# A change to a kernel

A Trainium2 kernel in raw Bass. Each change is traced through the code before it is run; then its result is given, and at the end why.

## The inputs

From the reference program:

~~~python
D_MODEL = 2048
BATCH = 1
SEQ = 256
DEPTH = 2
CHUNK = 64
N_EVEN = (DEPTH + 1) // 2
N_ODD = DEPTH // 2
DN_ALPHA = (2 * DEPTH) ** 0.25
DN_BETA = (8 * DEPTH) ** -0.25
LN_EPS = 1e-5
A_WIDTH = D_MODEL // 2
A_HEAD = 64
A_HEADS = A_WIDTH // A_HEAD
A_DECAY_LORA = 64
A_ICL_LORA = 64
A_GATE_LORA = 160
A_SIZES = (A_WIDTH, A_WIDTH, A_WIDTH, A_DECAY_LORA, A_ICL_LORA, A_GATE_LORA)
A_COLS = sum(A_SIZES)
A_GN_EPS = 64e-5
B_WIDTH = D_MODEL // 2
B_BLOCKS = 16
B_BLOCK = B_WIDTH // B_BLOCKS
B_CONV = 4
B_C = 8.0
B_COLS = 2 * B_WIDTH
EVEN_COLS = A_COLS + B_COLS
C_HEADS = 16
C_HEAD_DIM = 128
C_Q_RANK = 512
C_KV_RANK = 256
IDX_HEADS = 16
IDX_DIM = 64
TOPK_MAX = 256
Q_BLOCK = 128
ODD_SIZES = (C_Q_RANK, C_KV_RANK, IDX_DIM, IDX_HEADS)
ODD_COLS = sum(ODD_SIZES)
REL_BUCKETS = 32
REL_MAX_DIST = 128
D_FF = 5632
FFN_CONV = 3
PLE_DIM = 256
HEAD_DIM = 128
BLOCK = 128
WINDOW = 128
RMS_EPS = 1e-6
NEG_INF = -1e30
SWA_HEADS = 8
SWA_KV_HEADS = 2
MLA_HEADS = 4
MLA_V_DIM = 128
def setup_inputs(seed=0):
    out = dict(first_inputs(seed))
    for name, value in second_inputs(seed + 1).items():
        if name != "x":
            out[name + "_2"] = value
    return out
def setup_inputs(seed=0):
    import zlib
    import numpy as np
    out = dict(_drawn_inputs(seed))
    spreads = {}
    factors = {'rel_bias': 3.522,
     'ffn_conv_b': 5.077,
     'a_w2': 8.0,
     'a_a0': 6.912,
     'a_k_k': 8.0,
     'a_k_a': 8.0,
     'a_gn_g': 8.0,
     'a_gn_b': 8.0,
     'b_conv_b': 3.688,
     'b_b_r': 8.0,
     'b_b_i': 8.0,
     'c_q_norm': 8.0,
     'c_kv_norm': 8.0,
     'c_kidx_g': 8.0,
     'c_kidx_b': 8.0,
     'norm_g_2': 4.74,
     'swa_sink_2': 8.0,
     'mla_q_norm_2': 8.0,
     'mla_kv_norm_2': 8.0,
     'diff_subln_2': 8.0,
     'final_norm_2': 2.863}
    for name, (base, spread) in spreads.items():
        noise = np.random.default_rng([zlib.crc32(name.encode()), seed]).standard_normal(out[name].shape)
        drawn = base * np.exp(spread * noise) if base else spread * noise
        out[name] = __import__('jax').numpy.asarray(drawn.astype(out[name].dtype))
    for name, factor in factors.items():
        out[name] = (out[name] * factor).astype(out[name].dtype)
    return out
~~~

## The kernel

This version passes the check below. Parts that the changes do not touch are left out, as marked.

~~~python
from contextlib import ExitStack
import numpy as np
import concourse.bass as bass
from concourse import mybir
T = 256
P = 128
D = 2048
DT = D // P
DFF = 5632
FT = DFF // P
DEPTH = 2
# ... lines 12 to 24 stand in the diff
CHOSEN = -3.3e38
E_HALF = float(np.exp(-0.5))
VECS = [("ln1_g", 32), ("ln1_b", 32), ("ln2_g", 32), ("ln2_b", 32),
        ("cw0", 4 * FT), ("cw1", 4 * FT), ("cw2", 4 * FT), ("cb", 4 * FT),
        ("mu", 27), ("w0", 8), ("a0", 8), ("kk", 8), ("ka", 8), ("rk", 8), ("gng", 8), ("gnb", 8),
        ("bw0", 8), ("bw1", 8), ("bw2", 8), ("bw3", 8), ("bb", 8), ("br", 8), ("bi", 8), ("lam", 8),
        ("cqn", 4), ("ckvn", 2), ("kig", 1), ("kib", 1),
        ("ng", 32), ("fn", 16), ("mqn", 6), ("mkvn", 4), ("sub", 2), ("sink", 16), ("dlam", 512),
        ("inv", 1), ("rsign", 1), ("eps", 1), ("eps_rms", 1)]
MATS = [("ident", 128), ("ones", 128), ("bones", 128), ("rswap", 128),
        ("mask", 2 * 64), ("lmask", 6 * 64), ("twice", 64), ("onehot", 384), ("sel", 32), ("selt", 128), ("rest", 160)]
def columns(parts):
    at, n = {}, 0
    for name, width in parts:
        at[name] = n
        n += width
    return at, n
VCOL, NVEC = columns(VECS)
MCOL, NMAT = columns(MATS)
WEIGHTS = [
    ("ea", 9, 4096), ("bd", 1, 2048), ("eb", 2, 4096), ("lwa", 1, 1024), ("ec", 11, 4096),
    ("ev_out", 8, 4096),
    ("pq0", 1, 1536), ("up0", FT, 4096), ("down0", 32, FC * 256), ("pp0", 1, 2560), ("pg0", 8, 4096),
    ("od_in", 4, 4096), ("qidx", 1, 4096), ("uq", 2, 4096), ("uk", 1, 4096), ("uv", 1, 4096),
    ("od_out", 8, 4096),
    ("pq1", 1, 1536), ("up1", FT, 4096), ("down1", 32, FC * 256), ("pp1", 1, 2560), ("pg1", 8, 4096),
    ("in20", 6, 4096), ("muq0", 1, 2304), ("mukv0", 1, 2048), ("ib0", 17, 4096), ("out20", 8, 4096),
    ("in21", 6, 4096), ("muq1", 1, 2304), ("mukv1", 1, 2048), ("ib1", 17, 4096), ("out21", 8, 4096),
]
UNITS = {"ea": (9, 1), "eb": (2, 1), "ec": (11, 1), "ev_out": (8, 1), "up0": (FT, 1), "down0": (8, 4), "pq0": (3, 0), "pp0": (5, 0), "pg0": (8, 1),
         "od_in": (4, 1), "uq": (8, 0), "uk": (16, 0), "qidx": (4, 0), "od_out": (8, 1),
         "up1": (FT, 1), "down1": (8, 4), "pq1": (3, 0), "pp1": (5, 0), "pg1": (8, 1),
         "in20": (6, 1), "ib0": (17, 1), "out20": (8, 1),
         "in21": (6, 1), "ib1": (17, 1), "out21": (8, 1)}
SPLIT = ["ea", "eb", "ec", "ev_out", "up0", "down0", "pg0", "od_in", "qidx", "uq", "od_out", "up1", "down1", "pg1",
         "in20", "ib0", "out20", "in21", "ib1", "out21"]
QUERIES = ["qidx", "uq"]
WIDE = ["ea", "eb", "ec", "up0", "down0", "pg0", "od_in", "od_out", "up1", "down1", "pg1",
        "in20", "ib0", "out20", "in21", "ib1", "out21"]
EV_TILES = [24, 25, 26] + list(range(8, 16)) + list(range(0, 8)) + list(range(16, 24))
EV_HALVES = 16 + len(EV_TILES)
def place(p):
    for name, first, n in (("ea", 0, 9), ("eb", 9, 2), ("ec", 11, 11)):
        if p // 2 < first + n:
            return name, p // 2 - first, p % 2
LATENTS = [("k", 0), ("k", 1), ("k", 2), ("k", 3), ("v", 0), ("v", 1), ("k", 4), ("k", 5), ("v", 2), ("v", 3), ("k", 6),
           ("v", 4), ("v", 5), ("k", 7), ("v", 6), ("v", 7)]
LATENTS_AHEAD = 7
OPENING = {9: [(0, 0)], 10: [(1, 0)], 11: [(2, 0)], 13: [(0, 1)], 14: [(1, 1)], 15: [(2, 1)],
           16: [(0, 2)], 17: [(1, 2)], 18: [(2, 2)]}
OD_PIECES = [0, 1, 3, 2]
OD_TILES = [2 * piece + half for piece in OD_PIECES for half in range(2)]
IN2_ORDER = [6, 7, 8, 0, 1, 2, 3, 4, 5] + list(range(9, 23))
IN2_FIRST = 6
SLOTS = 28
WARM = 8
X_PARTS = 8
SLOT_PIECE = 3
GATE_SLOT = 12
DN_SLOTS = [18, 22]
def transposed(e):
    return 0 <= e < 20 and (e < 12 or e % 2 == 1)
def mixer_jobs():
    order = []
    def add(name, n=1):
        order.extend((name, i) for i in range(n))
    def norm(name):
        add(name + "_mean")
        add(name + "_mu")
        add(name + "_var")
    add("bd", 8)
    for k in range(4):
        order.extend([("la", k), ("lw", k)])
    add("ks")
    add("kb", 4)
    order.extend([("vt", 0), ("vt", 2)])
    for tt in range(2):
        for q in range(2):
            if tt or not q:
                for side in range(1 if tt else 2):
# ... lines 105 to 149 left out
    for l in range(2):
        add(f"rms{l}")
        add(f"mn{l}")
        add(f"mq{l}", 3)
        add(f"mk{l}", 2)
        add(f"mv{l}", 2)
        add(f"rope{l}", 2)
        order.append((f"v2t{l}", 0))
        for s in range(SLOTS):
            if s < 12:
                order.append((f"L{l}", s))
            elif s < 20 and s % 2 == 0:
                order.extend([(f"L{l}", s), (f"L{l}", s + 1)])
            if transposed(s - 1):
                order.append((f"PT{l}", s - 1))
            if transposed(s - 2):
                order.append((f"O{l}", s - 2))
            if s == 12:
                order.extend([(f"v2t{l}", 1), (f"v2t{l}", 2)])
            if s in DN_SLOTS:
                order.append((f"dn{l}", DN_SLOTS.index(s)))
    add("rms2")
    return {key: j for j, key in enumerate(order)}
def build(nc, dram, out):
    F = mybir.dt.float32
    ALU = mybir.AluOpType
    ACT = mybir.ActivationFunctionType
    AX = mybir.AxisListType
    ds = bass.ds
    JOB = mixer_jobs()
    PIECE0, UNIT0, STEP0 = {}, {}, {}
    piece_done = []
    HALF0 = {}
    g = u = s = halves = 0
    for name, n, _ in WEIGHTS:
        PIECE0[name], UNIT0[name], STEP0[name] = g, u, s
        if name in UNITS:
            units, per = UNITS[name]
            steps = 2 * n if name in SPLIT and name not in QUERIES else max(n, units)
            if name in SPLIT:
                HALF0[name] = halves
                piece_done += [("w_lo", halves + 2 * (k + 1)) for k in range(n)]
                halves += 2 * n
            else:
                piece_done += [("g_done", s + (k + 1) * steps // n) for k in range(n)]
            s += steps
            u += 2 * units if name in WIDE else units + (name == "ev_out")
        elif name == "uv":
            piece_done.append(("g_done", STEP0["uk"] + len(LATENTS)))
        else:
            last = {"bd": ("bd", 7), "lwa": ("lw", 3), "muq0": ("mq0", 2), "mukv0": ("mv0", 1),
                    "muq1": ("mq1", 2), "mukv1": ("mv1", 1)}[name]
            piece_done.append(("mb_done", JOB[last] + 1))
        g += n
    for k in (1, 2):
        piece_done[PIECE0["ev_out"] - k] = ("nfin", 8)
    ctx = ExitStack()
    with ctx:
        def sb(name, words):
            return ctx.enter_context(nc.sbuf_tensor(name, [P, words], F))
        ring = sb("ring", R3 * SLOT)
        vec = sb("vec", NVEC)
        mat = sb("mat", NMAT)
        omm = sb("omm", 27)
        omka = sb("omka", 8)
        spl = sb("spl", 6 * 8)
        relb = sb("relb", 16)
        posr = sb("posr", T)
        posc = sb("posc", 2)
        posi = ctx.enter_context(nc.sbuf_tensor("posi", [P, T + 2], mybir.dt.int32))
        small = sb("small", 64)
        pc = sb("pc", 8 * 4)
        sumbuf = sb("sumbuf", R3 * 2 * T)
        xtra = sb("xtra", 9 * T)
        early = sb("early", T)
        FR = mybir.dt.float32r
        arena = nc.sbuf_base + (-nc.sbuf_base) % 32
        sb("arena", 2 * DT * T + SCR + 2 * T)
        X = DT * T
        def named(name, at_, width, dt=F):
            return nc.alloc_sbuf_tensor_at(name, [P, width], dt, offset=arena + 4 * at_)
# ... lines 231 to 237 stand in the diff
        allv = all_r[:, :].rearrange("p (a t) -> p a t", t=T)
        xav = xa[:, :].rearrange("p (a t) -> p a t", t=T)
        xbv = xb[:, :].rearrange("p (a t) -> p a t", t=T)
        bank = [ctx.enter_context(nc.psum_tensor(f"bank{i}", [P, 512], F)) for i in range(R3 + MB)]
        def tiles(at, n, t=T):
            return scr[:, at:at + n * t].rearrange("p (a t) -> p a t", t=t)
        def v(name, i=0, n=1):
            return vec[:, VCOL[name] + i:VCOL[name] + i + n]
        def m(name, w=128, at=0):
            return mat[:, MCOL[name] + at:MCOL[name] + at + w]
        def spread(ap, n, w=T):
            return ap.rearrange("p (a o) -> p a o", o=1).broadcast_to([P, n, w])
        def repeat(ap, n):
            return ap.rearrange("p (o w) -> p o w", o=1).broadcast_to([ap.shape[0], n, ap.shape[1]])
        names = ["g_done", "mb_done", "warm", "in_vec", "in_mat", "in_x", "first_hi", "first_lo", "in_p", "in_bias", "bias_out", "out_done",
                 "dve", "act", "setup", "x_ready", "mixed", "ln_sum", "ln_shift", "ln_add", "ln_res", "pg_sig", "out_res", "ln_cent", "ln_sq", "ln_var", "ln_log", "ln_std",
                 "z_act", "z_dve", "xc_act", "xc_done", "up_act", "up_gelu", "up_h", "pg_m", "pg_act", "h_up", "lam_e",
                 "rg_sig", "rg_la", "rg_exp", "rg_a2", "rg_sqrt", "rg_scan", "xt_ones", "xt_ready", "rg_gate",
                 "wa_tanh", "wa_sig", "xc_used", "kk_rec", "k_d", "kk_sq", "kk_sum", "kk_log", "bon", "cum_l", "cum_e", "cum_d", "e_used",
                 "elem", "kb_tok", "tm", "mn", "nfin", "xq", "yq", "sq",
                 "gn_c", "gn_s", "gn_e", "gn_q", "gn_r", "zv_gate", "gate_g", "in_lg", "yb_hi", "yb_lo", "yb_done",
                 "c_sq", "c_q", "c_n", "k_c", "k_s", "k_e", "k_q", "k_n", "relu", "bv_w", "keep", "biased", "cq_hi", "cq_lo",
                 "at_max", "at_exp", "at_p", "y_hi",
                 "h_sq", "h_used", "x_gain", "scaled", "h_std", "h_ready", "g2_act", "m_sq", "m_q", "m_n",
                 "ln_y", "x_act", "x_two", "low_act", "g2_sig", "w_hi", "w_lo", "r_hi", "r_lo", "hh_r", "hh_lo", "kk_n", "k_a", "kk_r", "rope_r", "sincos", "rope_done", "t_max", "t_exp", "t_p", "d_sq", "d_q", "dl_e", "dl_s"]
        S = {n: ctx.enter_context(nc.semaphore(n)) for n in names}
        x_part = [ctx.enter_context(nc.semaphore(f"x_part{i}")) for i in range(4)]
        w_part = [ctx.enter_context(nc.semaphore(f"w_part{i}")) for i in range(3)]
        w_ready = [ctx.enter_context(nc.semaphore(f"w_ready{i}")) for i in range(R3)]
        bank_free = [ctx.enter_context(nc.semaphore(f"bank_free{i}")) for i in range(R3)]
        mb_free = [ctx.enter_context(nc.semaphore(f"mb_free{i}")) for i in range(MB)]
        block = ctx.enter_context(nc.Block())
        def slot_of(g):
            return ring[:, (g % R3) * SLOT:(g % R3 + 1) * SLOT]
        def wt(g, kt, cols):
            return slot_of(g)[:, 0:kt * cols].rearrange("p (k n) -> p k n", n=cols)
        def unit_bank(u):
            return bank[u % R3]
        def job_bank(j):
            return bank[R3 + j % MB]
        def job_free(j):
            return mb_free[j % MB]
        def freed(j):
            return j // MB + 2
        def rounds(eng, n, body):
            q, r = divmod(n, R3)
            if q < 2:
                q, r = 0, n
            if q:
                with eng.Fori(0, q) as i:
                    for k in range(R3):
                        body(k, i)
            for k in range(r):
                body(q * R3 + k, 0)
        def index(k, i, scale=1):
            return (i * (R3 * scale) + k * scale) if not isinstance(i, int) else k * scale
        def at(base, k, i, per):
            return base + k * per if isinstance(i, int) else i * (R3 * per) + (base + k * per)
        def steps_of(name):
            return 8 if name[:4] == "down" else 2
        def pick(ap, idx):
            return ap[:, idx:idx + 1] if isinstance(idx, int) else ap[:, ds(idx, 1)]
        def pick_tile(ap, idx, n=1):
            return ap[:, idx:idx + n, :] if isinstance(idx, int) else ap[:, ds(idx, n), :]
        Z = tiles(0, 27)
        ZR, ZK, ZV, WAG = Z[:, 0:8], Z[:, 8:16], Z[:, 16:24], Z[:, 24:27]
        GG = BM = tiles(6912, 8)
        KM = ZK
        GATE = tiles(8960, 8)
        RSIG, GAP = ZR, ZV
        SIGA, ISIG = xav[:, 0:8], xav[:, 8:16]
        CUM = ISIG
        XT = xtra[:, 0:8 * T].rearrange("p (a t) -> p a t", t=T)
        SIGW = xbv[:, 0:8]
        SE = sumbuf[:, 0:3 * T].rearrange("p (b t) -> p b t", t=T)
        KNB = sumbuf[:, 3 * T:5 * T]
        GNB = [sumbuf[:, (3 + n) * T:(4 + n) * T] for n in range(2)]
        LG = scr[:, SPL + 4096:SPL + 6144].rearrange("p (k n) -> p k n", n=P)
        VTOK = scr[:, 13056:15104].rearrange("p (t c) -> p t c", t=2)
        YT = tiles(15104, 16)
        XC = xbv[:, 0:8]
        KZ = xbv[:, 8:16]
        AR = xb[:, :].rearrange("p (a t x n) -> p a t x n", a=8, t=2, x=2)
        BF = [scr[:, SPL + 4096 * t:SPL + 4096 * t + 2048].rearrange("p (u x) -> p u x", u=16) for t in range(2)]
        GVB = [xtra[:, 1024 * t:1024 * (t + 1)].rearrange("p (u x) -> p u x", u=16) for t in range(2)]
        KF = [ring[:, SLOT + 512 * g:SLOT + 512 * (g + 1)].rearrange("p (u x) -> p u x", u=4) for g in range(4)]
        MN = [ring[:, SLOT + 512 * g:SLOT + 512 * (g + 1)].rearrange("p (u x n) -> p u x n", u=4, x=2) for g in range(4)]
        TM = [ring[:, 2 * SLOT + 256 * g:2 * SLOT + 256 * (g + 1)].rearrange("p (u x) -> p u x", u=4) for g in range(4)]
        def heads(g):
            return slice(8 * (g // 2) + g % 2, 8 * (g // 2) + 8, 2)
        CH = [slice(0, C), slice(C, 2 * C)]
        UU = [ring[:, 2 * SLOT + 2048 + 256 * g:2 * SLOT + 2048 + 256 * (g + 1)].rearrange("p (u x) -> p u x", u=4)
              for g in range(4)]
        BTOK = scr[:, 0:1024]
        KTOK = scr[:, 1024:2048]
        XQ = scr[:, 11008:12032]
        SAQ = scr[:, 12032:13056]
        ST = scr[:, 6144:6656].rearrange("p (a n) -> p a n", a=8)
        CC = tiles(0, 8)
        QQ = tiles(2048, 16)
        KH = tiles(6144, 16)
        VH = scr[:, 10240:14336].rearrange("p (h s x) -> p h s x", h=16, s=2)
        QI = tiles(14336, 8)
        BR = tiles(15360, 16)
        SQC = tiles(2048, 8)
        KEEP = xav[:, 0:2]
        SCORE = xav[:, 10:12]
        WORK = KEEP
        RL = xa[:, 512:2560].rearrange("p (b h t) -> p b h t", b=4, h=2)
        PB = xa[:, 512:1664].rearrange("p (b t) -> p b t", b=3)
        PT = xa[:, 1664:2432].rearrange("p (b t) -> p b t", b=2)
        WT = xtra[:, 8 * T:8 * T + 32].rearrange("p (q j) -> p q j", q=2)
        BV = xtra[:, 0:384]
        KB = xtra[:, 0:1152].rearrange("p (b t) -> p b t", b=3)
        def blocks(ap):
            return ap.rearrange("p (q t) -> p q t", t=P)
        def turned(ap):
            return blocks(ap)[:, :, ::-1]
        CQ_HI, CQ_LO = scrv[:, 24:28, :], scrv[:, 28:32, :]
        HH = tiles(0, FT)
        GU = xtra[:, 0:6 * T].rearrange("p (b x t) -> p b x t", b=3, x=2)
        PP = tiles(0, 16)
        spare = MCOL["mask"]
        EARLY = [[xtra[:, 8 * T:9 * T], posr[:, :]], [mat[:, spare + h * T:spare + (h + 1) * T] for h in range(2)],
                 [m("sel", T), early[:, :]]]
        def embedding_weights(name, k):
            n = dict((key, w) for key, _, w in WEIGHTS)[name] // 2
            w = wt(PIECE0[name], 2, n)
            return [(h, [(w[:, kk, (2 * k + h) * P:(2 * k + h + 1) * P], PIN[:, kk, :]) for kk in range(2)])
                    for h in range(2)]
        def embedding_tile(tile):
            return EARLY[tile // 2][tile % 2] if tile < 6 else PP[:, tile, :]
        PIN = xtra[:, 6 * T:8 * T].rearrange("p (a t) -> p a t", t=T)
        SG = scr[:, 4096:4096 + 1536].rearrange("p (b x) -> p b x", b=3)
        PR = tiles(0, 46)
        QM = xtra[:, 0:6 * T].rearrange("p (a t) -> p a t", t=T)
        OD = QM[:, 0:4]
        AG = QM[:, 0:5]
        G2 = xtra[:, 6 * T:9 * T].rearrange("p (b t) -> p b t", b=3)
        RT = xtra[:, 6 * T:9 * T]
        KN = mat[:, spare:spare + 4 * T].rearrange("p (a t) -> p a t", t=T)
        KR1 = mat[:, spare + 4 * T:spare + 5 * T]
        RN = KN
        DIST = tiles(13312, 2)
        DISTS = tiles(13824, 2)
        SQB = xtra[:, 0:6 * T].rearrange("p (b t) -> p b t", b=3)
        def squares(k):
            return SQB[:, 1 + (k - 1) % 2 if k else 0, :]
        SV, RV = xtra[:, 4 * T:5 * T], xtra[:, 5 * T:6 * T]
        SHIFTED = xtra[:, 0:2 * T].rearrange("p (a t) -> p a t", t=T)
        RX = vec[:, VCOL["cw0"] + 2 * T:VCOL["cw0"] + 3 * T]
        RC, RS = vec[:, VCOL["cw0"]:VCOL["cw0"] + T], vec[:, VCOL["cw0"] + T:VCOL["cw0"] + 2 * T]
        Y2 = PR[:, 30:46]
        P2 = scr[:, 11776:13312].rearrange("p (b q t) -> p b q t", b=3, q=2)
        PT2 = scr[:, 14336:15360].rearrange("p (b s t) -> p b s t", b=2, s=2)
        ANG = scr[:, 11776:12544]
        WHI, WLO = ([spl_r[:, 4096 * h + o:4096 * h + o + 2048].rearrange("p (k n) -> p k n", n=P)
                     for h in range(2)] for o in (0, 2048))
        DHI, DLO = ([dsp_r[:, FC * P * (2 * h + o):FC * P * (2 * h + o + 1)].rearrange("p (k n) -> p k n", n=P)
                     for h in range(2)] for o in range(2))
        HLO = scr_r[:, 0:HHW].rearrange("p (a t) -> p a t", t=T)
        HHI = scrv[:, FT:2 * FT, :]
        HCUT = [0, 10, 16, 22, 32, 34, FT]
        DOWN_FIRST = [scr_r[:, SPL + o:SPL + o + FC * P].rearrange("p (k n) -> p k n", n=P) for o in (0, FC * P)]
        H_SPLIT = [HCUT.index(c) for c in (16, 22, 34, FT)]
        def high_slot(tile):
            return (tile + 22 if tile < 10 else tile - 10) if tile < 32 else tile
        def high_part(c):
            return HHI[:, high_slot(HCUT[c]):high_slot(HCUT[c]) + HCUT[c + 1] - HCUT[c], :]
        def hidden_part(tensor, c):
            return tensor[:, HCUT[c]:HCUT[c + 1], :]
        FIRST_SECOND_HALF = {"up0": (8960, 16896), "up1": (0, 16896)}
        def first_weights(name, half):
            if name not in FIRST_SECOND_HALF or not half:
                return WHI[half], WLO[half]
            return [all_r[:, 2 * X + o:2 * X + o + 2048].rearrange("p (k n) -> p k n", n=P)
                    for o in FIRST_SECOND_HALF[name]]
        R_SPLIT = [name for name in SPLIT if name[:4] != "down" and name[:2] not in ("ib", "eb", "ec") and name not in QUERIES]
        def parts_of(name):
            return (2, 3, 0, 1) if name == "ev_out" else (0, 1, 2, 3)
        def halves_of(name):
            return (DHI, DLO, FC) if name[:4] == "down" else (WHI, WLO, DT)
        def rtiles(tensor, at_):
            return tensor[:, at_:at_ + DT * T].rearrange("p (a t) -> p a t", t=T)
        HI_LO = {"ea": (2 * X + 8960, 2 * X + 13056), "eb": (2 * X + 8960, 2 * X + 13056),
                 "ec": (2 * X + 8960, 2 * X + 13056), "up0": (2 * X + 12800, X),
                 "od_in": (2 * X + 15360, 0), "up1": (2 * X + 12800, 0),
                 "in20": (2 * X + 15360, X), "in21": (2 * X + 15360, X),
                 "ib0": (2 * X + 15360, X), "ib1": (2 * X + 15360, X),
                 "pg0": (2 * X + 5632, 2 * X + 9728), "pg1": (2 * X + 5632, 2 * X + 9728),
                 "od_out": (2 * X + 6144, 2 * X + 10240),
                 "out20": (2 * X, 2 * X + 7680), "out21": (2 * X, 2 * X + 7680)}
        SOURCE = {"ea": xav, "eb": xav, "ec": xav, "up0": xav, "od_in": xbv, "up1": xbv, "in20": xbv, "in21": xbv, "ib0": xbv, "ib1": xbv}
# ... lines 431 to 439 stand in the diff
        def pair(name, kk):
            if name[:4] == "down":
                a, b = kk, FT + high_slot(kk)
                return scrv[:, a:b + 1:b - a, :]
# ... lines 444 to 450 stand in the diff
            if name[:4] not in ("down", "od_o", "out2"):
                LOW0[name] = n_low
                n_low += 2 * UNITS[name][0]
        LN_NEXT = ("up0", "pg0", "up1", "pg1")
        def free_of(name, k):
            u = UNIT0[name] + k
            return bank_free[u % R3], 2 * (u // R3) + 4
        def freed_unit(name, k, half, i):
            u = wide_unit(name, k, half)
            return bank_free[u % R3], i * 4 + (2 * (u // R3) + 4)
        def query_weights(name, k, half):
            g = PIECE0[name] + k
            return slot_of(g)[:, 2048 * half:2048 * (half + 1)].rearrange("p (k n) -> p k n", n=P)
        def query_half_done(name, k, half):
            return STEP0[name] + 4 * k + 2 * (half + 1)
        def evicted(name, n, k):
            return free_of(name, k) if name == "ev_out" else (S["ln_res"], 16 * (n - 1) + 2 * k + 2)
        def evicted_tile(name, n, tile):
            if name != "ev_out":
                return S["ln_res"], 16 * (n - 1) + tile + 1
            return free_of(name, tile - 7)
        def low_side(name):
            return 0 if name[:4] == "down" or name in HI_LO and HI_LO[name][1] < HI_LO[name][0] else 1
        def wide_unit(name, k, half):
            return UNIT0[name] + 2 * k + half
        def sums(b, name):
            low = low_side(name)
            return b[:, (1 - low) * T:(2 - low) * T], b[:, low * T:(low + 1) * T]
        SU = sumbuf[:, :].rearrange("p (b x t) -> p b x t", b=R3, x=2)
        @block.sync
        def _(sp):
            def first_quarters():
                for q in range(4):
                    part = slice(4 * T * q, 4 * T * (q + 1))
                    sp.dma_start(xa[:, part], dram["x"][:, part]).then_inc(x_part[q], 16)
                    sp.dma_start(slot_of(0)[:, part], dram["ea"][0][:, part])\
                        .then_inc(w_part[q] if q < 3 else w_ready[0], 16)
            def constants():
                sp.dma_start(vec[:, :], dram["vec"]).then_inc(S["in_vec"], 16)
                sp.dma_start(mat[:, :], dram["mat"]).then_inc(S["in_mat"], 16)
                sp.dma_start(relb[0:32, :], dram["relb"]).then_inc(S["in_mat"], 16)
                sp.dma_start(posi[:, :], dram["posi"]).then_inc(S["in_mat"], 16)
            def embedding(l):
                sp.wait_ge(*((S["g_done"], STEP0["pp0"] + 5) if l else (S["xq"], 6)))
                sp.dma_start(PIN, dram["p"][l]).then_inc(S["in_p"], 16)
            def load(name, k):
                g = PIECE0[name] + k
                words = dram[name].shape[2]
                if g >= R3:
                    sem, value = piece_done[g - R3]
                    sp.wait_ge(S[sem], value)
                sp.dma_start(slot_of(g)[:, 0:words], dram[name][k]).then_inc(w_ready[g % R3], 16)
            def stream(name, n, before=None):
                words = dram[name].shape[2]
                for k in range(R3):
                    if before is not None and k in before:
                        before[k]()
                    if before is None or k:
                        load(name, k)
                q, r = divmod(n - R3, R3)
                if q < 2:
                    for k in range(R3, n):
                        load(name, k)
                    return
                with sp.Fori(0, q) as i:
                    for k in range(R3):
                        g = PIECE0[name] + R3 + k
                        sem, value = piece_done[g - R3]
                        sp.wait_ge(S[sem], i * (R3 * (2 if name in SPLIT else 1)) + value)
                        sp.dma_start(slot_of(g)[:, 0:words], dram[name][ds(i * R3 + (R3 + k), 1)]
                                     .rearrange("a p n -> (a p) n")).then_inc(w_ready[g % R3], 16)
                for k in range(R3 + q * R3, n):
                    load(name, k)
            stream("ea", 9, {0: first_quarters, 2: constants})
            load("bd", 0)
            for k in range(2):
                load("eb", k)
            load("lwa", 0)
            for k in range(11):
                load("ec", k)
            load("ev_out", 0)
            sp.wait_ge(S["g_done"], STEP0["ev_out"] - 2)
            sp.dma_start(scr[:, SPL + 4096:SPL + 6144], dram["lg"][0]).then_inc(S["in_lg"], 16)
            sp.wait_ge(S["elem"], 3)
            for part in range(X_PARTS):
                if part:
                    sp.wait_ge(S["in_x"], 16 * part)
                cols = slice(X // X_PARTS * part, X // X_PARTS * (part + 1))
# ... lines 539 to 563 left out
            stream("od_out", 8)
# ... lines 565 to 577 left out
        def _(pe):
            mm = nc.tensor.matmul
            def product(name, n_units=None, k0=0, after=None, last_half=None):
# ... lines 581 to 583 left out
                def unit(k, i):
                    u = u0 + k
                    pe.wait_ge(bank_free[u % R3], i * 2 + (2 * (u // R3) + 2))
                    for half in range(2):
# ... lines 588 to 594 left out
                        for kk in tile_order:
                            mm(out_, WHI[half][:, kk, :], rhi[:, kk, :], start=kk == tile_order[0], stop=False)
                        for kk in tile_order:
                            mm(out_, WHI[half][:, kk, :], rlo[:, kk, :], start=False, stop=False)
                        pe.wait_ge(S["w_lo"], at(HALF0[name] + half + 1, k, i, 2))
                        for kk in range(DT):
                            one = mm(out_, WLO[half][:, kk, :], rhi[:, kk, :], start=False, stop=kk == DT - 1)
# ... lines 602 to 629 left out
            def wide_half(name, k, half, i, first=False, count=1):
# ... lines 631 to 637 left out
                def from_high(first_, last):
                    for kk in range(first_, last):
                        if kk % 4 == 0:
                            pe.wait_ge(S["r_hi"], 4 * R_SPLIT.index(name) + kk // 4 + 1)
                        mm(main, WHI[half][:, kk, :], rhi[:, kk, :], start=kk == 0, stop=False,
                           skip_group_check=True)
                def from_low(first_, last):
                    for kk in range(first_, last):
                        if kk % 4 == 0:
                            pe.wait_ge(S["r_lo"], 4 * R_SPLIT.index(name) + kk // 4 + 1)
                        last_ = mm(low, WHI[half][:, kk, :], rlo[:, kk, :], start=False, stop=False,
                                   skip_group_check=True)
                    return last_
                def from_low_weights(first_, last):
                    for kk in range(first_, last):
                        last_ = mm(main, WLO[half][:, kk, :], rhi[:, kk, :], start=False, stop=kk == DT - 1,
# ... lines 654 to 663 left out
                else:
                    for kk in range(DT):
                        mm(b[:, :], WHI[half][:, kk, :], pair(name, kk), start=kk == 0, stop=False,
# ... lines 667 to 734 left out
            def down(name, after, last_half):
                l = int(name[4])
                def unit(k):
                    for piece in range(4):
                        pe.wait_ge(S["hh_lo"], 6 * l + H_SPLIT[piece])
                        for half in range(2):
# ... lines 741 to 748 left out
                            high, low = DOWN_FIRST if k + piece + half == 0 else (DHI[half], DLO[half])
                            pe.wait_ge(S["w_hi"], ready)
                            for kk in range(FC):
                                mm(b[:, :], high[:, kk, :], pair(name, piece * FC + kk),
                                   start=piece + kk == 0, stop=False, skip_group_check=True)
                            pe.wait_ge(S["w_lo"], ready)
                            for kk in range(FC):
                                one = mm(main, low[:, kk, :], HHI[:, high_slot(piece * FC + kk), :], start=False,
                                         stop=piece == 3 and kk == FC - 1, skip_group_check=True)
# ... lines 758 to 825 left out
            def first_piece():
# ... lines 827 to 832 left out
                for q in range(4):
                    pe.wait_ge(S["r_hi"], 4 * n + q + 1)
                    pe.wait_ge(S["r_lo"], 4 * n + q + 1)
                    for half in range(2):
# ... lines 837 to 841 left out
                        for kk in range(4 * q, 4 * q + 4):
                            mm(banks[half][:, :], WHI[half][:, kk, :], pair("ea", kk), start=kk == 0, stop=False,
# ... lines 844 to 848 left out
                        for kk in range(4 * q, 4 * q + 4):
                            one = mm(main, WLO[half][:, kk, :], rhi[:, kk, :], start=False, stop=kk == DT - 1,
# ... lines 851 to 947 left out
            def second_half(unit, tile, part):
# ... lines 949 to 954 left out
                for w, x in ((WHI, ev_hi), (WHI, ev_lo), (WLO, ev_hi)):
                    for j in range(4 * part, 4 * part + 4):
                        one = mm(out_, w[unit][:, 8 * tile + j, :], x[:, 8 + j, :],
                                 start=tile + j == 0 and w is WHI and x is ev_hi, stop=False, skip_group_check=True)
                if tile + part == 2:
                    one.then_inc(S["yb_done"], 1)
            def first_half(unit):
                outs = [unit_bank(EV0 + unit)[:, tile * T:(tile + 1) * T] for tile in range(2)]
                count = HALF0["ev_out"] + 2 * unit + 1
                for tile in range(2):
                    pe.wait_ge(S["w_hi"], count + tile)
                    for j in range(8):
                        if j % 4 == 0:
                            pe.wait_ge(S["r_hi"], 4 * EVN + 3 + j // 4)
                        mm(outs[tile], WHI[unit][:, 8 * tile + j, :], ev_hi[:, j, :], start=False, stop=False,
                           skip_group_check=True)
                    pe.wait_ge(S["w_lo"], count + tile)
                    for j in range(8):
                        mm(outs[tile], WLO[unit][:, 8 * tile + j, :], ev_hi[:, j, :], start=False, stop=False,
                           skip_group_check=True)
                for tile in range(2):
                    for j in range(8):
                        if j % 4 == 0:
                            pe.wait_ge(S["r_lo"], 4 * EVN + 3 + j // 4)
                        one = mm(outs[tile], WHI[unit][:, 8 * tile + j, :], ev_lo[:, j, :], start=False,
# ... lines 980 to 1151 left out
            def ev_after(k):
                norm_sums(0, "ev_out", xav, xbv, k)
# ... lines 1154 to 1156 left out
            product("ev_out", k0=2, after=ev_after, last_half=lambda: earlier_sums(0, "ev_out", xav, xbv))
            ffn(0, xav, xbv)
# ... lines 1159 to 1179 left out
            def queries(name, k):
# ... lines 1181 to 1185 left out
                for w, x in ((WHI, CQ_HI), (WHI, CQ_LO), (WLO, CQ_HI)):
                    if w is WLO:
# ... lines 1188 to 1190 left out
                    for tile in range(2):
                        for kk in range(4):
                            one = mm(unit_bank(u)[:, tile * T:(tile + 1) * T], w[half][:, 4 * kk + 2 * (k % 2) + tile, :],
                                     x[:, kk, :], start=tile + kk == 0 and w is WHI and x is CQ_HI, stop=w is WLO and kk == 3,
# ... lines 1195 to 1239 left out
            def opening(product_, part):
                n, first = R_SPLIT.index("od_out"), HALF0["od_out"]
                _, rhi, rlo = RHS["od_out"]
                pe.wait_ge(*((S["r_lo"], 4 * n + part + 1) if product_ == 1 else (S["r_hi"], 4 * n + part + 1)))
                for half in range(2):
                    u = wide_unit("od_out", 0, half)
                    main, low = sums(unit_bank(u), "od_out")
                    w, x, sum_ = ((WHI, rhi, main), (WHI, rlo, low), (WLO, rhi, main))[product_]
# ... lines 1248 to 1259 left out
            for t in range(16 + 3):
                if t < 16:
# ... lines 1262 to 1265 left out
                    for qt in range(2):
                        ns = P * (qt + 1)
                        one = mm(b[:, P * qt:P * qt + ns], QQ[:, t, qt * P:(qt + 1) * P], KH[:, t, 0:ns], start=True, stop=True)
# ... lines 1269 to 1287 left out
                for product_, part in OPENING.get(t, []):
# ... lines 1289 to 1291 left out
            norm_sums(2, "od_out", xbv, xav, 0)
            product("od_out", k0=1, after=lambda k: norm_sums(2, "od_out", xbv, xav, k),
                    last_half=lambda: earlier_sums(2, "od_out", xbv, xav))
            ffn(1, xbv, xav)
# ... lines 1296 to 1409 left out
        def _(act):
# ... lines 1411 to 1421 left out
            def fresh(name, k):
# ... lines 1423 to 1427 left out
                src = xbv if name == "pg0" else xav
# ... lines 1429 to 1457 left out
            def split_queries(name, k, half, steps):
# ... lines 1459 to 1461 left out
                A(WHI[half], query_weights(name, k, half), ACT.Copy).then_inc(S["w_hi"], 1)
# ... lines 1463 to 1469 left out
            def down_first(name):
                g = PIECE0[name]
                act.wait_ge(w_ready[g % R3], 16 * (g // R3 + 1))
                A(DOWN_FIRST[0], wt(g, FC, 2 * P)[:, :, 0:P], ACT.Copy).then_inc(S["w_hi"], 1)
# ... lines 1474 to 1575 left out
            def ffn(l, x):
# ... lines 1577 to 1616 left out
                normed(f"down{l}", 2 * l + 1, x, xbv if l == 0 else xav)
# ... lines 1618 to 1644 left out
            for q in range(4):
# ... lines 1646 to 1649 left out
                for half in range(2):
                    A(WHI[half][:, part, :], w_first[:, part, half * P:(half + 1) * P], ACT.Copy)\
# ... lines 1652 to 1756 left out
            def second_half(unit):
# ... lines 1758 to 1761 left out
                for tile in range(2):
                    A(WHI[unit][:, 8 * tile:8 * tile + 8, :], w[:, 8:16, tile * P:(tile + 1) * P], ACT.Copy)\
                        .then_inc(S["yb_hi"], 1)
            def first_half(unit):
                w = wt(PIECE0["ev_out"] + unit, DT, 2 * P)
                act.wait_ge(S["yb_done"], unit + 1)
                for tile in range(2):
                    A(WHI[unit][:, 8 * tile:8 * tile + 8, :], w[:, 0:8, tile * P:(tile + 1) * P], ACT.Copy)\
# ... lines 1770 to 1847 left out
            normed("ev_out", 0, xav, xbv)
            ffn(0, xav)
# ... lines 1850 to 1894 left out
            for k in range(8):
                u = UNIT0["uq"] + k
                act.wait_ge(S["g_done"], STEP0["uq"] + k + 1)
                A(turned(QQ[:, 2 * k:2 * k + 2, :].rearrange("p a t -> p (a t)")), blocks(unit_bank(u)[:, :]), ACT.Copy)\
# ... lines 1899 to 1916 left out
            for t in range(16 + 3):
# ... lines 1918 to 1930 left out
                if 0 <= t - 3 < 16:
                    h = t - 3
                    b = job_wait(("O", h))
                    A(RHS["od_out"][1][:, h, :], b[:, 0:T], ACT.Copy).then_inc(S["r_hi"] if h % 4 == 3 else S["y_hi"], 1)
                if LATENTS_AHEAD + t < len(LATENTS):
                    latent(LATENTS_AHEAD + t)
                if t in (5, 7):
                    split("od_out", 0, 0, 1, ((t - 5) // 2,))
            normed("od_out", 2, xbv, xav)
            ffn(1, xbv)
# ... lines 1941 to 2084 left out
        def _(ve):
# ... lines 2086 to 2109 left out
            def fresh_low(name, k):
# ... lines 2111 to 2118 left out
                for i in range(2 * k, 2 * k + 2):
                    if nxt:
                        _, hi, lo = RHS[nxt]
                        one = stt(lo[:, i, :], xav[:, i, :], v("ng", 16 * n + i), hi[:, i, :].bitcast(F), ALU.mult, ALU.subtract)
                        if i % 4 == 3:
                            one.then_inc(S["r_lo"], 1)
                    else:
                        one = ts(xbv[:, i, :], xav[:, i, :], v("fn", i))
# ... lines 2127 to 2152 left out
            def split_queries(name, k, half):
                ve.wait_ge(S["w_hi"], HALF0[name] + 2 * k + half + 1)
                tt(WLO[half], query_weights(name, k, half), WHI[half].bitcast(F), ALU.subtract).then_inc(S["w_lo"], 1)
# ... lines 2156 to 2208 left out
            for q in range(4):
                part = slice(4 * q, 4 * q + 4)
                rhs("ea", q, q + 1)
                for half in range(2):
# ... lines 2213 to 2216 left out
                    tt(WLO[half][:, part, :], w_first[:, part, half * P:(half + 1) * P], WHI[half][:, part, :].bitcast(F),
# ... lines 2218 to 2233 left out
            def shift(p):
# ... lines 2235 to 2277 left out
            for p in range(EV_HALVES + 1):
# ... lines 2279 to 2282 left out
                if p:
                    shift(p - 1)
# ... lines 2285 to 2401 left out
            def second_half(unit, tile):
# ... lines 2403 to 2405 left out
                tt(WLO[unit][:, part, :], w[:, 8:16, tile * P:(tile + 1) * P], WHI[unit][:, part, :].bitcast(F),
                   ALU.subtract).then_inc(S["yb_lo"], 1)
            def first_half(unit):
                w = wt(PIECE0["ev_out"] + unit, DT, 2 * P)
                for tile in range(2):
                    part = slice(8 * tile, 8 * tile + 8)
                    ve.wait_ge(S["w_hi"], HALF0["ev_out"] + 2 * unit + tile + 1)
                    tt(WLO[unit][:, part, :], w[:, 0:8, tile * P:(tile + 1) * P], WHI[unit][:, part, :].bitcast(F),
# ... lines 2414 to 2661 left out
            def ffn(l, x, res):
# ... lines 2663 to 2690 left out
                tt(DOWN_FIRST[1], wt(PIECE0[down], FC, 2 * P)[:, :, 0:P], DOWN_FIRST[0].bitcast(F), ALU.subtract)\
# ... lines 2692 to 2726 left out
            normed("ev_out", 0, xav, xbv)
            ffn(0, xav, xbv)
# ... lines 2729 to 2808 left out
            for t in range(16 + 4):
# ... lines 2810 to 2822 left out
                if 0 <= t - 4 < 16:
                    h = t - 4
                    b = job_wait(("O", h))
                    n = 4 * R_SPLIT.index("od_out") + h // 4 + 1
                    ve.wait_ge(*((S["r_hi"], n) if h % 4 == 3 else (S["y_hi"], 3 * (h // 4) + h % 4 + 1)))
                    _, hi, lo = RHS["od_out"]
# ... lines 2829 to 2843 left out
                if t in (6, 8):
                    split("od_out", 0, 0, 1, (t // 2 - 3,))
            normed("od_out", 2, xbv, xav)
            ffn(1, xbv, xav)
# ... lines 2848 to 2867 left out
            def angles_of_cosine():
# ... lines 2869 to 2875 left out
                linked(V.reduce_sum(small[:, 40:44], ANG[:, 0:T].rearrange("p (n d) -> p n d", n=4), axis=AX.X),
# ... lines 2877 to 2888 left out
            for l in range(2):
# ... lines 2890 to 2941 left out
                for s in range(SLOTS):
                    k, half = SLOT_PIECE + s // 2, s % 2
                    t, b3 = s, 8 * (s % 3)
                    if t < 20:
# ... lines 2946 to 2952 left out
                        if not mla:
# ... lines 2954 to 2956 left out
                            link(V.reduce_max(small[:, b3:b3 + 2], P2[:, t % 3], axis=AX.X))
                        else:
                            link(V.reduce_max(small[:, b3:b3 + 2], bq, axis=AX.X))
# ... lines 2960 to 3004 left out
                residual(f"out2{l}", xav, xav)
            rms(2)
            for part in range(4):
                sl = slice(4 * part, 4 * part + 4)
                ve.wait_ge(S["x_gain"], part + 1)
                tt(xbv[:, sl, :], xbv[:, sl, :], repeat(RX, 4), ALU.mult).then_inc(S["h_ready"], 1)
# ... lines 3011 to 3050 left out
def _layout(a):
# ... lines 3052 to 3079 left out
    for l in range(2):
        up = a["ffn_w_up"][l].reshape(D, 2, FT, P).transpose(0, 2, 1, 3).reshape(D, 2 * DFF)
        d[f"up{l}"] = _tiled(up, 16, 256)
        d[f"down{l}"] = _tiled(a["ffn_w_down"][l], FC, 256)
# ... lines 3084 to 3104 left out
    d["od_out"] = _tiled(a["od_w_out"][0], 16, 256)
# ... lines 3106 to 3144 left out
~~~

## The check

Each version is built for the chip and then run in the instruction-level simulator with its race detector on. The run must end, and the outputs must be finite and agree with the reference within bounds. A version can fail by a data race, a semaphore race, a deadlock, NaN or inf, wrong values, a read of memory that it has not written, or a refusal by the build. The simulator fills memory that was never written with NaN and refuses most reads of bytes that still belong to an earlier tile. The race detector takes semaphore waits and drains, with what follows from them, as order. Queue order serves between TensorE's matmuls and transposes, except in the row-tile case below; on another engine it does not order a compute instruction's write after an earlier compute instruction's read, whatever the distance. It also counts as data races, when nothing orders them, two engines on one PSUM bank and 32-partition quadrant, reads included; two matmuls from different row tiles of one tiling mode into one bank and quadrant; and two Pool instructions in which different Q7 cores both read or both write the same 16 partitions, the cores being counted from each operand's start partition. A wait on an engine's compute instruction covers its earlier compute instructions. Most reads of SBUF or PSUM bytes last written under another tensor's name are refused, padding included.

## Change 1, to the kernel above

~~~diff
--- before.py
+++ after.py
@@ -12,13 +12,14 @@
 ALPHA = float((2 * DEPTH) ** 0.25)
 AT = 8
 C = 64
-SPL = 19456
+SPL = 19456 + 1
 SLOT = 4096
 R3 = 3
 MB = 5
 FC = 11
 HHW = FT * T
-SCR = 2 * (HHW + FC * 2 * P) - 2 * T
+SCR = 2 * (HHW + FC * 2 * P) - 2 * T + 4
+SHIFTS = {"pg0": 1, "pg1": 2, "od_out": 3}
 PI_BELOW = 3.1415925
 BIG_NEG = -1e30
 NOT_ALLOWED = -3.0e38
@@ -231,7 +232,7 @@
         xa, xb, scr = named("xa", 0, X), named("xb", X, X), named("scr", 2 * X, SCR)
         xa_r, xb_r = named("xa_r", 0, X, FR), named("xb_r", X, X, FR)
         scr_r, spl_r = named("scr_r", 2 * X, 2 * HHW, FR), named("spl_r", 2 * X + SPL, 8192, FR)
-        dsp_r = named("dsp_r", 2 * X + 2 * HHW, 4 * FC * P, FR)
+        dsp_r = named("dsp_r", 2 * X + 2 * HHW + 3, 4 * FC * P, FR)
         rstd = named("rstd", 2 * X + SCR, 2 * T)
         all_r = named("all_r", 0, 2 * X + SCR, FR)
         scrv = scr_r[:, :].rearrange("p (a t) -> p a t", t=T)
@@ -431,9 +432,9 @@
         RHS = {name: (SOURCE[name], rtiles(all_r, hi), rtiles(all_r, lo)) for name, (hi, lo) in HI_LO.items()
                if name in SOURCE}
         RHS.update({"ev_out": (YT, rtiles(scr_r, 4864), rtiles(scr_r, 0)),
-                    "pg0": (xav, rtiles(scr_r, 5632), rtiles(scr_r, 9728)),
-                    "od_out": (QQ, rtiles(scr_r, 6144), rtiles(scr_r, 10240)),
-                    "pg1": (xbv, rtiles(scr_r, 5632), rtiles(scr_r, 9728))})
+                    "pg0": (xav, rtiles(scr_r, 5632 + SHIFTS["pg0"]), rtiles(scr_r, 9728 + SHIFTS["pg0"])),
+                    "od_out": (QQ, rtiles(scr_r, 6144 + SHIFTS["od_out"]), rtiles(scr_r, 10240 + SHIFTS["od_out"])),
+                    "pg1": (xbv, rtiles(scr_r, 5632 + SHIFTS["pg1"]), rtiles(scr_r, 9728 + SHIFTS["pg1"]))})
         for l in range(2):
             RHS[f"out2{l}"] = (Y2, rtiles(scr_r, 0), rtiles(scr_r, 7680))
         FOLLOWS = {"pg0": ("od_in", None), "pg1": ("in20", 0), "out20": ("in21", 1), "out21": (None, 2)}
@@ -444,7 +445,9 @@
             a, b = sorted(at_ // T + kk for at_ in HI_LO[name])
             if name not in SOURCE:
                 a, b = a - 2 * X // T, b - 2 * X // T
-                return scrv[:, a:b + 1:b - a, :]
+                shift = SHIFTS.get(name, 0)
+                shifted = scr_r[:, shift:shift + 80 * T].rearrange("p (a t) -> p a t", t=T)
+                return shifted[:, a:b + 1:b - a, :]
             return allv[:, a:b + 1:b - a, :]
         LOW0, n_low = {}, 0
         for name in WIDE:
~~~

### Trace

1. The hunks, in order.
 - Constants: `SPL` goes 19456 → 19457, `SCR` gains 4 words, and `SHIFTS` is new (pg0 1, pg1 2, od_out 3).
 - Tensor names: `dsp_r` moves up 3 words. `rstd`, at `2 * X + SCR`, moves up 4. `all_r` and the arena grow by 4.
 - `RHS` for pg0, od_out and pg1: the high and low operand tiles in `scr_r` move up 1, 3 and 2 words.
 - `pair`: for names not in `SOURCE`, the view is cut from `scr_r` at the shift.
 - No semaphore, wait, PSUM bank or job changes.

2. Space, in words from the start of `scr`. HHW = 44·256 = 11264, so the old SCR was 2·(11264+2816)−512 = 27648 and the new one is 27652. `rstd` is 27652..28164. `dsp_r` starts at 22528+3 and is 5632 long, so it ends at 28163. `spl_r` is 19457..27649. The arena ends at 27652+512 = 28164, so all fit. Growth is 16 bytes a partition. Every address stays a multiple of 4 bytes, which is the Trainium skill's rule for fp32 operands on the SBUF page.

3. Does the new `spl_r` meet a different neighbour? `WHI[0]` is 19457..21505, `WLO[0]` 21505..23553, `WHI[1]` 23553..25601 and `WLO[1]` 25601..27649. The last stays below `rstd` at 27652. Below, `BR = tiles(15360, 16)` and the od_in high side both end at 19456, and `YT` ends at 19200. `LG`, its DMA and `BF` all use `SPL`, so writer and reader move together. No new pair arises.

4. Do the down weights meet new parts? `DHI[0]` is 22531..23939, over `WLO[0]` and `WHI[1]` as before. `DLO[0]` is 23939..25347, inside `WHI[1]`. `DHI[1]` is 25347..26755, over `WHI[1]` and `WLO[1]`. `DLO[1]` is 26755..28163, over `WLO[1]` and `rstd`. The hidden high tiles end at 22528. `DOWN_FIRST` is 19457..20865 and 20865..22273. Part 4 of the hidden tiles (slots 32 and 33) is 19456..19968, and part 5 is 19968..22528. Each weight half overlaps the same parts as before: the first both, the second only part 5.

5. Is `pair` consistent with `RHS`? For pg0 the tiles are 22+kk and 38+kk, so `shifted[:, 22:39:16]` at kk = 0 gives words 5632+1 and 9728+1, equal to `RHS`. At kk = 15 the tiles are 37 and 53. For od_out the tiles are 24 and 40, giving 6147 and 10243, also equal. The view needs 3+20480 words, within 22528. `out20` and `out21` get shift 0. Both sides use `scr_r`, so the name is unchanged. `low_side` compares unshifted numbers and keeps its answers.

6. Do the pg operands strike anything? pg0 holds 5633..13825 and pg1 5634..13826. `SG` ends at 5632 and `PP` at 4096. The od_in and in20 high sides start at 15360. The hidden tiles underneath are read by the down product. The layer norm feeding pg needs the sums of every output tile, so those reads precede the write by data flow, though the exact waits are left out. No suspicion remains from these shifts.

7. od_out with shift 3. High tile h is 6147+256h..6403+256h and low tile h is 10243+256h..10499+256h. The live tensors are `KH = tiles(6144, 16)`, head h at 6144+256h, and `VH = scr[:, 10240:14336]` viewed "p (h s x)", head h at 10240+256h. Before the change, high h lay exactly on `KH[h]` and low h exactly on `VH[h]`. Now high h also covers words 0..2 of `KH[h+1]`, and low h covers words 0..2 of `VH[h+1]`.

8. High side: is `KH[h+1]` finished when ACT writes high h? ACT in iteration t takes `h = t - 3` after `job_wait(("O", h))`. `KH[h+1]` is read by `mm(b..., QQ[:, t, ...], KH[:, t, 0:ns])` in PE iteration h+1. The PE loop has 16+3 trips, matching ACT's lag of 3, which puts O(h) at iteration h+3. PE matmuls complete in program order, and a wait covers earlier instructions. For h = 0 the wait on O(0) covers the scores of head 1. For h = 15, words 0..2 of `VH[0]` are struck, long after O(0). This side is closed by the O(h) wait.

9. Low side: is `VH[h+1]` finished when DVE writes low h? DVE in iteration t takes `h = t - 4`, waits `job_wait(("O", h))`, then `r_hi` or `y_hi` for ACT's high h, and the subtraction into `lo` follows. `VH[h+1]` is the value operand of O(h+1), issued after O(h). Neither wait speaks of O(h+1). For h = 0 at t = 4, low 0 is 10243..10499 and `VH[1]` begins at 10496, so words 10496..10498 are hit.

10. Could another DVE wait cover O(h+1)? In mid loop, a wait for reuse of a two-deep `PT` buffer might, and those lines are left out. The tail is the harder test. At t = 18, h = 14, low 14 is 13827..14083 and `VH[15]` begins at 14080. The printed DVE waits are O(14) and `y_hi` ≥ 3·3+2+1 = 12. ACT raises that count after its own wait on O(14). No scores remain after t = 15, so no later head's work drags in O(15). PE runs O(15) after O(14) with no printed order against DVE. Its stationary read covers token block s = 0, columns 0..2, exactly the overwritten words.

11. Low 15 reaches 14339, words 0..2 of `QI`. `BR` at 15360 already overlaps the upper half of `QI`, so the index queries are spent by then. `latent` fills `VH` from ACT through t = 8 (7+8 = 15), and for each head that fill must precede its O. The fill lines are not printed, but this adds no stronger conflict.

12. Weighing. Space, names, `pair` and the weight buffers hold. The od_out low side loses its alignment with `VH`: DVE writes the first three words of the next head's values while the PE read of O(h+1) is ordered by none of the printed waits. Landing early, the write would also spoil head h+1, but the missing order is there on every schedule, so the race detector should meet it first. The reservation is an unseen DVE wait that also covers O(15). The forecast is a data race in SBUF.

Verdict before the run: it fails with a data race (chance of passing: 13 in 100).

### Result

The version was refused by the build.

~~~text
AssertionError: SBUF tensor spl_r_55 offset=193700 not aligned to 32
  line 3144, in kernel: build(nc, dram, out)
  line 234, in build: scr_r, spl_r = named("scr_r", 2 * X, 2 * HHW, FR), named("spl_r", 2 * X + SPL, 8192, FR)
  line 231, in named: return nc.alloc_sbuf_tensor_at(name, [P, width], dt, offset=arena + 4 * at_)
~~~

## Trying a fix

`spl_r` is refused: 193700 = 32·6053 + 4. `arena` is rounded to 32 bytes, so `named` needs word offsets divisible by 8. `SPL` = 19457 leaves 1, the `+ 3` of `dsp_r` leaves 3, and `SCR` = 27652 leaves 4 for `rstd`. The element-size rule of step 2 is not enough. The shifts belong in views of tensors with aligned starts, and `SCR` must grow by 8. Growth by 4 or 8 also breaks `allv`: 8192 + 27652 is no multiple of `T`, so that view has to stop at the last whole tile. Steps 9 and 10 hold too: low h at shift 3 takes the first words of `VH[h+1]` before O(h+1) is ordered. Its entry alone returns to 0, since moving `VH` would touch `DIST` and `QI`.

~~~diff
--- before.py
+++ after.py
@@ -19,6 +19,6 @@
 FC = 11
 HHW = FT * T
-SCR = 2 * (HHW + FC * 2 * P) - 2 * T + 4
-SHIFTS = {"pg0": 1, "pg1": 2, "od_out": 3}
+SCR = 2 * (HHW + FC * 2 * P) - 2 * T + 8
+SHIFTS = {"pg0": 1, "pg1": 2, "od_out": 0}
 PI_BELOW = 3.1415925
 BIG_NEG = -1e30
@@ -232,10 +232,10 @@
         xa, xb, scr = named("xa", 0, X), named("xb", X, X), named("scr", 2 * X, SCR)
         xa_r, xb_r = named("xa_r", 0, X, FR), named("xb_r", X, X, FR)
-        scr_r, spl_r = named("scr_r", 2 * X, 2 * HHW, FR), named("spl_r", 2 * X + SPL, 8192, FR)
-        dsp_r = named("dsp_r", 2 * X + 2 * HHW + 3, 4 * FC * P, FR)
+        scr_r, spl_r = named("scr_r", 2 * X, 2 * HHW, FR), named("spl_r", 2 * X + SPL - 1, 8192 + 1, FR)
+        dsp_r = named("dsp_r", 2 * X + 2 * HHW, 4 * FC * P + 3, FR)
         rstd = named("rstd", 2 * X + SCR, 2 * T)
         all_r = named("all_r", 0, 2 * X + SCR, FR)
         scrv = scr_r[:, :].rearrange("p (a t) -> p a t", t=T)
-        allv = all_r[:, :].rearrange("p (a t) -> p a t", t=T)
+        allv = all_r[:, 0:(2 * X + SCR) // T * T].rearrange("p (a t) -> p a t", t=T)
         xav = xa[:, :].rearrange("p (a t) -> p a t", t=T)
         xbv = xb[:, :].rearrange("p (a t) -> p a t", t=T)
@@ -394,6 +394,6 @@
         ANG = scr[:, 11776:12544]
         WHI, WLO = ([spl_r[:, 4096 * h + o:4096 * h + o + 2048].rearrange("p (k n) -> p k n", n=P)
-                     for h in range(2)] for o in (0, 2048))
-        DHI, DLO = ([dsp_r[:, FC * P * (2 * h + o):FC * P * (2 * h + o + 1)].rearrange("p (k n) -> p k n", n=P)
+                     for h in range(2)] for o in (1, 2049))
+        DHI, DLO = ([dsp_r[:, FC * P * (2 * h + o) + 3:FC * P * (2 * h + o + 1) + 3].rearrange("p (k n) -> p k n", n=P)
                      for h in range(2)] for o in range(2))
         HLO = scr_r[:, 0:HHW].rearrange("p (a t) -> p a t", t=T)
~~~

All `named` offsets become multiples of 8 words: `spl_r` 19456, `dsp_r` 22528, `rstd` 27656. The views keep shifts 1 and 3, and `spl_r` ends at 27649, `dsp_r` at 28163, inside the arena end 28168. `allv` again has 140 tiles. With od_out at 0, high h and low h lie on `KH[h]` and `VH[h]` alone. The risks are left-out lines that use `spl_r` or `dsp_r` directly, the 32 bytes added per partition, and pg operands meeting an unprinted neighbour. None looks likely. Chance of passing: 77 in 100.

The patched version passed the check.

The pass confirms that the odd starts work as views of aligned tensors; the version was not run on a chip. This cures the refusal and gives up the od_out shift. No run tested that hunk alone, and the missing order against O(h+1) rests partly on left-out DVE waits. "moving `VH` would touch `DIST`" is not new: `VH` at 10240..14336 already covers `DIST` from 13312; `QI` would be a new neighbour.

## Why change 1 failed

The build requires the byte offset of every SBUF tensor that `named` places here by `alloc_sbuf_tensor_at` to be a multiple of 32; the rule comes from the assertion, and the code hints at it by rounding `arena` up to 32. Before the change, `SPL` = 19456, `2 * HHW` = 22528 and the old `SCR` = 27648 were all multiples of 8 words, so every tensor placed by `named` began on that grain. The views inside a tensor are not held to it.

On a chip. The build refuses this version, so no program exists and nothing reaches a chip.

The trace in hindsight. Step 2 went wrong. It closed placement with "Every address stays a multiple of 4 bytes, which is the Trainium skill's rule for fp32 operands". That is the rule for an operand's start; it was taken, unchecked, as the rule for where a tensor may be placed. The line `arena = nc.sbuf_base + (-nc.sbuf_base) % 32` pointed to a coarser grain.

Step 1 noted that `all_r` grew by 4 words, but neither it nor step 2 divided the new width by `T` for `allv`. Step 12 then repeated the error of step 2 by counting space as holding.

The overlap of low tile h with `VH[h+1]` in steps 7 and 9 is arithmetically right, but no run reached it, and step 12's "on every schedule" went beyond the printed waits. The patched version does not have the overlap, since `SHIFTS["od_out"]` is 0. A build refusal comes before any race in any case.

To carry over. When a change shifts tensors placed by `alloc_sbuf_tensor_at`, take each tensor's byte offset modulo 32 separately from the element alignment of operands, including tensors such as `rstd` that move through a changed size. Check too that each resized tensor still divides into the tiles of its rearranged views.
